# A change to a kernel

A Trainium2 kernel in raw Bass. Each change is traced through the code before it is run; then its result is given, and at the end why.

## The inputs

From the reference program:

~~~python
D_MODEL = 1024
BATCH = 1
SEQ = 1024
DEPTH = 2
DEC_BATCH = 1
DEC_SEQ = 32
PAST_LEN = 256
CHUNK = 64
N_MIXERS = 2
N_GDN_LAYERS = (DEPTH + 1) // 2
N_MLSTM_LAYERS = DEPTH // 2
GDN_HEADS = 8
GDN_DK = 128
GDN_DV = 128
GDN_KW = GDN_HEADS * GDN_DK
GDN_VW = GDN_HEADS * GDN_DV
GDN_QKV = 2 * GDN_KW + GDN_VW
GDN_IN = GDN_QKV + GDN_VW + 2 * GDN_HEADS
CONV_W = 4
DT_MIN = 1e-3
DT_MAX = 0.1
ML_HEADS = 8
ML_DK = 64
ML_DV = 128
ML_KW = ML_HEADS * ML_DK
ML_VW = ML_HEADS * ML_DV
ML_IN = 2 * ML_KW + 2 * ML_VW + 2 * ML_HEADS
FFN_HIDDEN = ((-(-8 * D_MODEL // 3)) + 255) // 256 * 256
RMS_EPS = 1e-6
L2_EPS = 1e-6
NEG = -1e30
kernel_name = "hybrid_gdn_mlstm_streaming_step"
_drawn_inputs = setup_inputs
def setup_inputs(seed: int = 0) -> dict:
    key = jax.random.key(seed)
    ks = jax.random.split(key, 24)
    f32 = jnp.float32
    NG, NM = N_GDN_LAYERS, N_MLSTM_LAYERS
    def nrm(k, shape, s):
        return s * jax.random.normal(k, shape, f32)
    dt = jnp.exp(jax.random.uniform(ks[10], (NG, GDN_HEADS), f32, math.log(DT_MIN), math.log(DT_MAX)))
    return {
        "x_prompt": nrm(ks[0], (BATCH, SEQ, D_MODEL), 1.0),
        "x_sample": nrm(ks[1], (DEC_BATCH, DEC_SEQ, D_MODEL), 1.0),
        "state_gdn_conv": nrm(ks[2], (NG, DEC_BATCH, CONV_W - 1, GDN_QKV), 1.0),
        "state_gdn_S": nrm(ks[3], (NG, DEC_BATCH, GDN_HEADS, GDN_DK, GDN_DV), 0.1),
        "state_mlstm_C": nrm(ks[4], (NM, DEC_BATCH, ML_HEADS, ML_DK, ML_DV), 0.3),
        "state_mlstm_n": nrm(ks[5], (NM, DEC_BATCH, ML_HEADS, ML_DK), 0.3),
        "state_mlstm_m": nrm(ks[6], (NM, DEC_BATCH, ML_HEADS), 1.0),
        "norm_mix": 1.0 + nrm(ks[7], (DEPTH, D_MODEL), 0.01),
        "gdn_w_in": nrm(ks[8], (NG, D_MODEL, GDN_IN), D_MODEL ** -0.5),
        "gdn_conv_w": nrm(ks[9], (NG, CONV_W, GDN_QKV), CONV_W ** -0.5),
        "gdn_a_log": jnp.log(jax.random.uniform(ks[11], (NG, GDN_HEADS), f32, 1.0, 16.0)),
        "gdn_dt_bias": dt + jnp.log(-jnp.expm1(-dt)),
        "gdn_norm": 1.0 + nrm(ks[12], (NG, GDN_DV), 0.01),
        "gdn_w_out": nrm(ks[13], (NG, GDN_VW, D_MODEL), GDN_VW ** -0.5),
        "ml_w_in": nrm(ks[14], (NM, D_MODEL, ML_IN), D_MODEL ** -0.5),
        "ml_b_i": nrm(ks[15], (NM, ML_HEADS), 0.1),
        "ml_b_f": 3.0 + nrm(ks[16], (NM, ML_HEADS), 0.5),
        "ml_norm": 1.0 + nrm(ks[17], (NM, ML_VW), 0.01),
        "ml_w_out": nrm(ks[18], (NM, ML_VW, D_MODEL), ML_VW ** -0.5),
        "norm_ffn": 1.0 + nrm(ks[19], (DEPTH, D_MODEL), 0.01),
        "ffn_w_gu": nrm(ks[20], (DEPTH, D_MODEL, 2 * FFN_HIDDEN), D_MODEL ** -0.5),
        "ffn_w_down": nrm(ks[21], (DEPTH, FFN_HIDDEN, D_MODEL), FFN_HIDDEN ** -0.5),
        "norm_final": 1.0 + nrm(ks[22], (D_MODEL,), 0.01),
    }
def setup_inputs(seed=0):
    import zlib
    import numpy as np
    out = dict(_drawn_inputs(seed))
    spreads = {}
    factors = {'gdn_norm': 5.902, 'ml_norm': 8.0, 'norm_ffn': 4.747, 'norm_final': 5.652}
    for name, (base, spread) in spreads.items():
        noise = np.random.default_rng([zlib.crc32(name.encode()), seed]).standard_normal(out[name].shape)
        drawn = base * np.exp(spread * noise) if base else spread * noise
        out[name] = __import__('jax').numpy.asarray(drawn.astype(out[name].dtype))
    for name, factor in factors.items():
        out[name] = (out[name] * factor).astype(out[name].dtype)
    return out
~~~

## The kernel

This version passes the check below. Parts that the changes do not touch are left out, as marked.

~~~python
import math
from contextlib import ExitStack
import concourse.bass as bass
from concourse import mybir
ALU = mybir.AluOpType
ACT = mybir.ActivationFunctionType
AX = mybir.AxisListType
F32 = mybir.dt.float32
F32R = mybir.dt.float32r
BF16 = mybir.dt.bfloat16
P = 128
PROMPT = 1024
# ... lines 13 to 23 left out
TILES = 9
BATCHES = 3
HIST = 3
TAPS = 4
GCOL = PROMPT + HIST
CW = GCOL + SAMPLE
# ... lines 30 to 35 stand in the diff
def tile_cols(c):
    start = c * P if c < TILES - 1 else GCOL
# ... lines 38 to 40 left out
def semaphores(nc, ctx, tag, again=False):
    made = []
    def sem(name):
        if again:
            made.append(nc.alloc_semaphore(name=f"{tag}_{name}"))
            return made[-1]
        return ctx.enter_context(nc.semaphore(f"{tag}_{name}"))
    def zero():
        if made:
            nc.clear_and_free_semaphores(made)
# ... lines 51 to 61 left out
class WeightStream:
    def __init__(self, nc, tk, ctx, sem, name, ring, stages=2):
        self.nc, self.ring, self.stages, self.one = nc, ring, stages, tk.one
        buf = lambda s, *a: ctx.enter_context(nc.sbuf_tensor(f"{name}_{s}", *a))
# ... lines 66 to 80 left out
    def split(self, pool, j, stage_slot, landed_count, ring_slot, halves=(0, 1)):
        nc = self.nc
        pool.wait_ge(self.landed[stage_slot], landed_count)
        for h in halves:
# ... lines 85 to 87 left out
            nc.gpsimd.tensor_tensor(hi, st, one, ALU.mult).then_inc(self.hi_done, 1)
# ... lines 89 to 94 left out
class Norm:
# ... lines 96 to 98 left out
        self.nc, self.tk, self.gain, self.slots, self.r = nc, tk, gain, slots, r
# ... lines 100 to 119 left out
    def scalar(self, act):
        nc, tk, r = self.nc, self.tk, self.r
# ... lines 122 to 134 left out
        def high(n):
            for i, half in enumerate(self.HALVES):
                act.wait_ge(self.h_done, 2 * n + i + 1)
                nc.scalar.copy(tk.hi[:, half, unit_cols(n)], self.slot(n)[:, half]).then_inc(self.hi_done, 1)
# ... lines 139 to 151 left out
        nc, tk = self.nc, self.tk
# ... lines 153 to 176 left out
def norm_phase(nc, tk, gain, tag):
    with ExitStack() as ctx:
        sem = semaphores(nc, ctx, tag)
        buf = lambda s, *a: ctx.enter_context(nc.sbuf_tensor(f"{tag}_{s}", *a))
# ... lines 181 to 183 left out
        block = ctx.enter_context(nc.Block())
# ... lines 185 to 203 left out
def ffn_phase(nc, tk, gain, w_gu, w_down, tag):
    TURN = FB // 2
    B = 6
    U = 4 * NU + NU * KB
    ps, x = tk.ps, tk.x
    with ExitStack() as ctx:
        sem = semaphores(nc, ctx, tag)
        buf = lambda s, *a: ctx.enter_context(nc.sbuf_tensor(f"{tag}_{s}", *a))
        ws = WeightStream(nc, tk, ctx, sem, tag, B)
# ... lines 213 to 234 left out
        block = ctx.enter_context(nc.Block())
# ... lines 236 to 262 left out
        def _(pe):
            norm.tensor(pe)
            with pe.Fori(0, TURN) as t:
                for b in range(4):
                    ws.wait_ready(pe, t * B + b)
# ... lines 268 to 279 left out
                ws.wait_ready(pe, t * B + 5)
# ... lines 281 to 291 left out
        def _(act):
            norm.scalar(act)
            with act.Fori(0, TURN) as t:
                for j in range(2):
# ... lines 296 to 299 left out
                    for n in range(NU):
                        act.wait_ge(hid_done, t * 6 + (j * NU + NU + n + 1))
                        act.wait_ge(unit_done, t * U + U)
                        nc.scalar.copy(hid_hi[:, j, n], hid[:, n]).then_inc(hi_done, 1)
        @block.vector
        def _(dve):
            norm.vector(dve)
            with dve.Fori(0, TURN) as t:
                for j in range(2):
                    for n in range(NU):
# ... lines 310 to 312 left out
                        nc.vector.tensor_tensor(hid[:, n], silu[:, n], ps[:, NU + n, 0:UNIT],
                                                ALU.mult).then_inc(hid_done, 1)
# ... lines 315 to 317 left out
                for n in range(NU):
                    for m in range(KB):
                        dve.wait_ge(unit_done, t * U + (U + 4 * NU + n * KB + m + 1))
                        dve.wait_ge(added, t * (NU * KB) + 4)
                        nc.vector.tensor_tensor(x[:, m, unit_cols(n)], x[:, m, unit_cols(n)],
                                                ps[:, DOWN[m % 4], 0:UNIT], ALU.add).then_inc(added, 1)
def load_phase(nc, tk, x_prompt, x_sample):
    ps, x = tk.ps, tk.x
    with ExitStack() as ctx:
        sem = semaphores(nc, ctx, "load")
        buf = lambda s, *a: ctx.enter_context(nc.sbuf_tensor(f"load_{s}", *a))
        rows = buf("rows", [P, 3, D], F32)
        landed = [sem(f"rows_landed{s}") for s in range(3)]
        made, turned, copied = sem("constants_made"), sem("turned"), sem("copied")
        block = ctx.enter_context(nc.Block())
# ... lines 333 to 341 left out
        @block.gpsimd
        def _(pool):
            n = 0
            def step(op):
                nonlocal n
                n += 1
                op.then_inc(made, 1)
                pool.wait_ge(made, n)
# ... lines 350 to 353 left out
            step(nc.gpsimd.affine_select(out=tk.ident[:], in_=tk.ones[:], compare_op=ALU.is_equal, fill=0.0,
                                         base=0, pattern=[[1, P]], channel_multiplier=-1))
            step(nc.gpsimd.affine_select(out=tk.upto[:], in_=tk.ones[:], compare_op=ALU.is_ge, fill=0.0,
                                         base=0, pattern=[[1, P]], channel_multiplier=-1))
            step(nc.gpsimd.memset(tk.later_neg[:], 0.0))
# ... lines 359 to 368 stand in the diff
                step(nc.gpsimd.affine_select(out=view[:, :, 1], in_=view[:, :, 1], compare_op=ALU.is_ge, fill=0.0,
                                             base=s - 1, pattern=[[2 * s, blocks], [0, s]], channel_multiplier=-1))
        @block.tensor
        def _(pe):
            pe.wait_ge(made, 5)
            for c in range(TILES):
                pe.wait_ge(landed[c % 3], 16 * (c // 3 + 1))
                for half in range(2):
                    if c >= 2:
                        pe.wait_ge(copied, 2 * (c - 2) + half + 1)
                    for k in range(4):
                        mm = pe.transpose(ps[:, (c % 2) * 2 + half, k * P:k * P + size(c)],
                                          rows[0:size(c), c % 3, (half * 4 + k) * P:(half * 4 + k + 1) * P],
                                          tk.ident[0:size(c), 0:size(c)])
# ... lines 383 to 388 stand in the diff
                    src = ps[:, (c % 2) * 2 + half].rearrange("p (k t) -> p k t", k=4)[:, :, 0:size(c)]
                    nc.vector.tensor_copy(x[:, half * 4:half * 4 + 4, c * P:c * P + size(c)], src).then_inc(copied, 1)
            dve.wait_ge(copied, 2 * TILES)
def store_phase(nc, tk, gain, y_prompt, y_sample):
    ps, x = tk.ps, tk.x
    H = KB // 2
    with ExitStack() as ctx:
        sem = semaphores(nc, ctx, "store")
        buf = lambda s, *a: ctx.enter_context(nc.sbuf_tensor(f"store_{s}", *a))
# ... lines 398 to 404 left out
        block = ctx.enter_context(nc.Block())
# ... lines 406 to 409 left out
        def turn_back(engine, copy, half):
# ... lines 411 to 478 left out
def out_phase(nc, tk, w_out, tag):
    ps, x = tk.ps, tk.x
    with ExitStack() as ctx:
        sem = semaphores(nc, ctx, tag)
        buf = lambda s, *a: ctx.enter_context(nc.sbuf_tensor(f"{tag}_{s}", *a))
# ... lines 484 to 489 left out
        block = ctx.enter_context(nc.Block())
# ... lines 491 to 510 left out
        def _(act):
            for n in range(NU):
                nc.scalar.copy(tk.hi[:, :, unit_cols(n)], x[:, :, unit_cols(n)]).then_inc(hi_done, 1)
# ... lines 514 to 531 left out
        def _(dve):
# ... lines 533 to 537 left out
            with dve.Fori(0, KB // 2) as t:
                for b in range(2):
                    for n in range(NU):
                        dve.wait_ge(unit_done, t * 6 + (6 + 3 * b + n + 1))
                        cols = x[:, bass.ds(t * 2 + b, 1), unit_cols(n)].rearrange("p a t -> p (a t)")
                        nc.vector.tensor_tensor(cols, cols, ps[:, 3 * b + n, 0:UNIT],
                                                ALU.add).then_inc(added, 1)
def gdn_phase(nc, tk, a):
    ps = tk.ps
    B = 4
    U = B * NU
    w_in = a["gdn_w_in"][0].rearrange("(k p) f -> p k f", p=P)
    def fill(r, l, place):
# ... lines 551 to 565 left out
    NQ = 5
    with ExitStack() as ctx:
        sem = semaphores(nc, ctx, "gdn", again=True)
        buf = lambda s, *a: ctx.enter_context(nc.sbuf_tensor(f"gdn_{s}", *a))
# ... lines 570 to 583 left out
        hg = buf("head_gates", [P, NQ + 1, TILES], F32)
# ... lines 585 to 587 left out
        exp_d = buf("exp_d", [P, BATCHES, P], F32)
        mt = buf("mt", [P, BATCHES, P], F32)
# ... lines 590 to 595 stand in the diff
        v_tok = buf("v_tok", [P, 2, BATCHES, P], F32)
        y = buf("y", [P, P], F32)
# ... lines 598 to 601 left out
        def load(sp, t, ahead, b):
            ws.load(sp, t * B + (ahead * B + b), b % 2, w_in[:, :, bass.ds(t * P + (ahead * P + b * D), P)])
# ... lines 604 to 611 left out
        osq_done, oss_done, oln_done, ors_done = sem("osq_done"), sem("oss_done"), sem("oln_done"), sem("ors_done")
        prep_done, expd_done, e_done, gam_done = sem("prep_done"), sem("expd_done"), sem("e_done"), sem("gam_done")
# ... lines 614 to 619 stand in the diff
        s_in, s_out, s_init = sem("state_landed"), sem("state_stored"), sem("state_zeroed")
        o_normed, final_done = sem("o_normed"), sem("final_done")
        block = ctx.enter_context(nc.Block())
        @block.sync
        def _(sp):
# ... lines 625 to 633 left out
            def head(t, ahead):
                for b in range(1, B) if ahead >= 1 else ():
# ... lines 636 to 646 left out
            for b in range(1, B):
# ... lines 648 to 659 left out
        @block.gpsimd
        def _(pool):
# ... lines 662 to 664 left out
            def weights(t, ahead, b, halves):
                if 0 in halves and (b >= 2 or ahead >= 1):
# ... lines 667 to 683 stand in the diff
                                weights(t, k, b, (half,))
            weights(0, 0, 0, (0, 1))
            pool.wait_ge(pro.ab_done, NU)
            for b in range(1, B):
# ... lines 688 to 693 left out
        @block.tensor
        def _(pe):
            def piece(t, n, only_third=None):
                u, k = n // KB, n % KB
                b, cols = u // NU, unit_cols(u % NU)
                if n % (NU * KB) == 0:
                    ws.wait_ready(pe, t * B + b)
# ... lines 701 to 718 left out
            def prepare(t, r, pieces):
                if r > 0:
                    pe.wait_ge(tok_done, t * 6 + 2 * r)
                for i in range(BATCHES):
                    mm = pe.matmul(ps[:, 2, i * P:(i + 1) * P],
                                   hg[:, NQ, 3 * r + i:3 * r + i + 1].to_broadcast([P, P]), tk.upto[:],
                                   start=True, stop=True)
# ... lines 726 to 732 stand in the diff
                                       start=True, stop=True)
                    mm.then_inc(prep_done, 1)
                for i in range(BATCHES):
                    mm = pe.transpose(ps[:, 5, i * P:(i + 1) * P], qkv[:, 1, tile_cols(3 * r + i)], tk.ident[:])
                mm.then_inc(prep_done, 1)
                pieces(r, 0, "P")
                pe.wait_ge(expd_done, t * 3 + (r + 1))
                pe.wait_ge(e_done, t * 3 + (r + 1))
                for i in range(BATCHES):
# ... lines 742 to 763 stand in the diff
                for i in range(BATCHES):
                    mm = pe.matmul(ps[:, 5, i * P:(i + 1) * P], wz[:, i], z[:, par, 1, i], start=True, stop=True)
                mm.then_inc(pz_done, 1)
                pieces(r, l, "B")
            def chain_step(t, r, s):
                par, i = r % 2, s // 3
                c = 3 * r + i
                g = c // 8
                if s % 3 == 0:
# ... lines 773 to 775 left out
                    elif c < 8:
# ... lines 777 to 782 left out
                elif s % 3 == 1:
                    pe.wait_ge(y_done, t * 9 + (c + 1))
                    pe.matmul(ps[:, 6, P:2 * P], z[:, par, 1, i], y[:], start=True, stop=True).then_inc(chain, 1)
# ... lines 786 to 793 left out
            def head(t, more, past):
                n = 0
                def pieces(r, l, place):
                    nonlocal n
                    for _ in range(fill(r, l, place) if more else 0):
                        piece(t + 1, n)
                        n += 1
# ... lines 801 to 803 left out
                for r in range(BATCHES + 1):
                    if r < BATCHES:
                        prepare(t, r, pieces)
                    for l in range(LEVELS):
                        if r < BATCHES:
                            join_w(t, r, l)
                        pieces(r, l, "A")
                        if r > 0 and 2 * l < 9:
                            chain_step(t, r - 1, 2 * l)
                        if r < BATCHES:
                            join_z(t, r, l, pieces)
                        else:
                            pieces(r, l, "B")
                        if r > 0 and 2 * l + 1 < 9:
                            chain_step(t, r - 1, 2 * l + 1)
# ... lines 819 to 826 stand in the diff
                            o_sums(t - 1, u)
                pieces(BATCHES, 0, "T")
# ... lines 829 to 843 left out
            for g in range(2):
                pe.transpose(ps[0:R, g, 0:P], tails[:, g].rearrange("p f h -> p (f h)"), tk.ident[:]).then_inc(tails_turned, 1)
        @block.scalar
        def _(act):
            def evacuate(t, u, first):
# ... lines 849 to 851 left out
                if b == 3:
                    dst = tk.x[:, bass.ds(t, 1), unit_cols(n)].rearrange("p a t -> p (a t)")
                    act.sem_inc(ws.act_checked, 1)
                    nc.scalar.copy(dst, src).then_inc(evacuated, 1)
# ... lines 856 to 861 left out
                if n < NU - 1:
                    nc.scalar.copy(raw[:, b % 2, start:start + UNIT], src).then_inc(evacuated, 1)
                else:
                    cut = PROMPT - n * UNIT
                    nc.scalar.copy(raw[:, b % 2, start:start + cut], src[:, 0:cut])
                    nc.scalar.copy(raw[:, b % 2, PROMPT + 2 * HIST:], src[:, cut:]).then_inc(evacuated, 1)
# ... lines 868 to 903 left out
            def prepare(t, r, pieces):
# ... lines 905 to 907 left out
                if r > 0:
                    act.wait_ge(made, t * 9 + 3 * r)
# ... lines 910 to 915 left out
                par = r % 2
                for i in range(BATCHES):
                    op = nc.scalar.mul(k_tail[:, par, i], ps[:, 5, i * P:(i + 1) * P],
                                       hg[:, 3, 3 * r + i:3 * r + i + 1])
                op.then_inc(tok_done, 1)
                pieces(r, 0, "P")
# ... lines 922 to 930 stand in the diff
                    act.wait_ge(chain, t * 27 + (3 * c + 2))
                    nc.scalar.copy(v_new[:], ps[:, 6, P:2 * P]).then_inc(vn_done, 1)
                elif s % 3 == 2:
# ... lines 934 to 937 left out
                    nc.scalar.copy(o[:, c * P:c * P + w], ps[:, 7, 0:w]).then_inc(o_done, 1)
            def head(t, more, past):
                n = 0
                def pieces(r, l, place):
                    nonlocal n
                    for _ in range(fill(r, l, place) if more else 0):
                        if n % KB == KB - 1:
                            evacuate(t + 1, n // KB, False)
                        n += 1
                nc.scalar.preload_act_table_set("natural_log_exp_and_others")
                act.wait_ge(cols_taken, t + 1)
                for r in range(BATCHES + 1):
                    if r < BATCHES:
                        prepare(t, r, pieces)
                    for l in range(LEVELS):
                        if r < BATCHES:
                            copy_w(t, r, l)
# ... lines 955 to 960 stand in the diff
                        if r == 2 and 1 <= l < 1 + NU:
# ... lines 962 to 1007 left out
        def _(dve):
# ... lines 1009 to 1015 left out
            def convolve(h, ch, tap):
                src, slot = raw[:, ch % 2], ch % 2
                out = conv[:, ch] if ch < 2 else qkv[:, 2, 0:CW]
                if tap == 0:
# ... lines 1020 to 1027 left out
                    nc.vector.tensor_scalar(out, src[:, 0:CW], hw[:, ch:ch + 1], None,
                                            ALU.mult).then_inc(conv_steps, 1)
                    return
                dve.wait_ge(conv_steps, h * 9 + (3 * ch + tap))
                nc.vector.scalar_tensor_tensor(
                    out=out, in0=src[:, tap:tap + CW], scalar=hw[:, tap * 3 + ch:tap * 3 + ch + 1],
                    in1=out, op0=ALU.mult, op1=ALU.add).then_inc(conv_done if tap == TAPS - 1 else conv_steps, 1)
            def scale(h, i):
                cols = slice(i % 3 * CU, (i % 3 + 1) * CU)
                dve.wait_ge(rs_done, h * 6 + (i + 1))
                nc.vector.tensor_tensor(qkv[:, i // 3, cols], conv[:, i // 3, cols], rs[:, i % 2],
                                        ALU.mult).then_inc(unit_len, 1)
            def prepare(t, r):
                par = r % 2
                dve.wait_ge(prep_done, t * 15 + (5 * r + 1))
                for i in range(BATCHES):
                    c = 3 * r + i
                    op = nc.vector.scalar_tensor_tensor(out=gam[:, i], in0=ps[:, 2, i * P:(i + 1) * P],
                                                        scalar=hg[:, 1, c:c + 1], in1=tk.later_neg[:],
                                                        op0=ALU.subtract, op1=ALU.add)
# ... lines 1048 to 1062 stand in the diff
                dve.wait_ge(expd_done, t * 3 + (r + 1))
                if r < 2:
                    op = nc.vector.tensor_tensor(qd[:, par].rearrange("p i c -> p (i c)"),
                                                 qkv[:, 0, 3 * r * P:(3 * r + 3) * P],
                                                 exp_d[:].rearrange("p i c -> p (i c)"), ALU.mult)
                else:
                    for i in range(BATCHES):
# ... lines 1070 to 1089 stand in the diff
                c = 3 * r + i
                g = c // 8
                if s % 3 == 0:
                    dve.wait_ge(chain, t * 27 + (3 * c + 1))
                    dve.wait_ge(tok_done, t * 6 + (2 * r + 2))
                    nc.vector.scalar_tensor_tensor(out=y[:], in0=ps[:, 6, 0:P], scalar=hg[:, 2, c:c + 1],
                                                   in1=v_tok[:, par, i], op0=ALU.mult, op1=ALU.add).then_inc(y_done, 1)
                elif s % 3 == 2:
                    dve.wait_ge(chain, t * 27 + (3 * c + 3))
                    dve.wait_ge(s_done, t * 9 + c) if c else dve.wait_ge(s_init, t + 1)
                    nc.vector.scalar_tensor_tensor(out=state[:, g], in0=state[:, g], scalar=hg[:, 4, c:c + 1],
                                                   in1=ps[:, 6, 2 * P:3 * P], op0=ALU.mult, op1=ALU.add).then_inc(s_done, 1)
            def finish(t, n):
                dve.wait_ge(ors_done, t * 3 + (n + 1))
                cols = o[:, unit_cols(n)]
                nc.vector.scalar_tensor_tensor(out=cols, in0=cols, scalar=gain[:, 0:1], in1=o_work[n],
                                               op0=ALU.mult, op1=ALU.mult).then_inc(o_normed, 1)
# ... lines 1107 to 1109 left out
                nc.vector.tensor_tensor(dst, dst, cols, ALU.mult).then_inc(final_done, 1)
            def head(t, more, past):
                for r in range(BATCHES + 1):
                    if r < BATCHES:
                        prepare(t, r)
                    for l in range(LEVELS):
                        if r > 0 and 2 * l < 9:
                            chain_step(t, r - 1, 2 * l)
                        if r < BATCHES:
                            join(t, r, l)
                        for u in O_FINISH[l] if r == 0 and past else ():
                            finish(t - 1, u)
                        if r > 0 and 2 * l + 1 < 9:
                            chain_step(t, r - 1, 2 * l + 1)
# ... lines 1124 to 1157 left out
def gdn_prologue(nc, tk, sem, buf, a, w_in, ws, gates, conv_w, hist, gain, raw, qkv, rows, ab_t):
    ps = tk.ps
# ... lines 1160 to 1167 left out
    step = sem("p_gate_steps")
    H = HEADS
    def sync(sp):
# ... lines 1171 to 1174 left out
        sp.dma_start(rate[:], a["gdn_a_log"].to_broadcast([P, H])).then_inc(small_in, 16)
        sp.dma_start(dtb[:], a["gdn_dt_bias"].to_broadcast([P, H])).then_inc(small_in, 16)
    def gpsimd(pool):
# ... lines 1178 to 1183 left out
        nc.gpsimd.tensor_tensor(ws.hi[:, 1, :, 0:2 * H], st,
                                tk.one[:][:, :, None].to_broadcast([P, KB, 2 * H]), ALU.mult).then_inc(w_hi, 1)
# ... lines 1186 to 1191 left out
    def tensor(pe):
# ... lines 1193 to 1199 left out
        pe.transpose(ps[:, 7, 0:R], rows[0:R, 0], tk.ident[0:R, 0:R]).then_inc(turned, 1)
        pe.transpose(ps[:, 7, R:R + RH], rows[0:RH, 1], tk.ident[0:RH, 0:RH]).then_inc(turned, 1)
# ... lines 1202 to 1225 left out
    def vector(dve):
        def after(n):
# ... lines 1228 to 1238 left out
        nc.vector.tensor_tensor(tmp[:, 0], ab[:, :, 0:H], dtb[:][:, None, :].to_broadcast([P, TILES, H]),
                                ALU.add).then_inc(step, 1)
# ... lines 1241 to 1243 left out
        nc.vector.scalar_tensor_tensor(out=tmp[:, 1], in0=tmp[:, 3], scalar=-2.0, in1=tmp[:, 0],
                                       op0=ALU.mult, op1=ALU.add).then_inc(step, 1)
        after(7)
        nc.vector.tensor_tensor(tmp[:, 0], tmp[:, 3], tmp[:, 1], ALU.add).then_inc(step, 1)
        after(9)
        nc.vector.scalar_tensor_tensor(out=gates[:, 5], in0=tmp[:, 0], scalar=-1.0,
                                       in1=rate[:][:, None, :].to_broadcast([P, TILES, H]),
                                       op0=ALU.mult, op1=ALU.mult).then_inc(step, 1)
        after(10)
        nc.vector.tensor_scalar(gates[:, 5, TILES - 1], gates[:, 5, TILES - 1],
                                tk.upto[:, SAMPLE - 1:SAMPLE], None, ALU.mult).then_inc(step, 1)
        after(12)
        nc.vector.tensor_scalar(tmp[:, 3], tmp[:, 2], 1.0, -1.0, ALU.add, ALU.mult).then_inc(step, 1)
# ... lines 1257 to 1259 left out
        nc.vector.tensor_scalar(gates[:, 0, TILES - 1], gates[:, 0, TILES - 1],
                                tk.upto[:, SAMPLE - 1:SAMPLE], None, ALU.mult).then_inc(step, 2)
# ... lines 1262 to 1264 left out
        nc.vector.scalar_tensor_tensor(out=gates[:, 3].rearrange("p c h -> p (c h)"),
                                       in0=gates[:, 1].rearrange("p c h -> p (c h)"), scalar=-1.0,
                                       in1=ps[:, 7, 0:TILES * H], op0=ALU.mult, op1=ALU.add).then_inc(step, 1)
        after(21)
        nc.vector.tensor_scalar(gates[:, 2], tmp[:, 0], -1.0, None, ALU.mult).then_inc(step, 1)
# ... lines 1270 to 1274 left out
def mlstm_phase(nc, tk, a):
    ps = tk.ps
    B = 3
# ... lines 1278 to 1281 left out
    NQ = 5
    with ExitStack() as ctx:
        sem = semaphores(nc, ctx, "ml", again=True)
        buf = lambda s, *sh: ctx.enter_context(nc.sbuf_tensor(f"ml_{s}", *sh))
# ... lines 1286 to 1291 left out
        hg = buf("head_gates", [P, NQ + 1, TILES], F32)
# ... lines 1293 to 1305 left out
        def load(sp, t, ahead, b):
            if b == 0:
                ws.wait_stage(sp, t * B + ahead * B)
# ... lines 1309 to 1319 left out
        floor_done, tok_done, made = sem("floor_done"), sem("tok_done"), sem("p_and_q_made")
# ... lines 1321 to 1326 left out
        block = ctx.enter_context(nc.Block())
# ... lines 1328 to 1387 left out
        def _(pe):
# ... lines 1389 to 1430 left out
            def chunk(t, r, i):
                par, c = r % 2, 3 * r + i
# ... lines 1433 to 1458 left out
            def head(t, more):
                n = 0
                def pieces(count):
                    nonlocal n
                    for _ in range(count if more else 0):
                        piece(t + 1, n)
                        n += 1
# ... lines 1466 to 1486 left out
        def _(act):
# ... lines 1488 to 1508 left out
            def prepare(t, r, pieces):
                par = r % 2
# ... lines 1511 to 1538 left out
            def head(t, more):
                n = 0
                def pieces(count):
                    nonlocal n
                    for _ in range(count if more else 0):
                        if n % 3 == 2:
                            evacuate(t + 1, n // 3, False)
                        n += 1
# ... lines 1547 to 1581 left out
        def _(dve):
            def take(dst, src):
                return nc.vector.tensor_scalar(dst, src, 1.0, None, ALU.mult)
            def prepare(t, r):
                par = r % 2
# ... lines 1587 to 1601 left out
                nc.vector.tensor_tensor(qs[0:MDK, par].rearrange("p i c -> p (i c)"),
                                        qkv[0:MDK, 0, 3 * r * P:(3 * r + 3) * P],
                                        q_scale[0:MDK].rearrange("p i c -> p (i c)"), ALU.mult).then_inc(made, 1)
            def chunk(t, r, i):
                par, c = r % 2, 3 * r + i
# ... lines 1607 to 1613 left out
                nc.vector.scalar_tensor_tensor(out=part, in0=ps[:, 7, 0:P], scalar=-1.0, in1=floor[:, par, i],
                                               op0=ALU.mult, op1=ALU.max).then_inc(negative_done, 1)
# ... lines 1616 to 1626 left out
            def head(t, more):
# ... lines 1628 to 1646 left out
                for n in range(NU):
                    dve.wait_ge(ss_done, t * 3 + (n + 1))
                    dve.wait_ge(den2_done, t + 1)
                    nc.vector.tensor_tensor(rs[:, n], ps[:, 6 + n % 2, 0:UNIT], den[:, unit_cols(n)],
                                            ALU.add).then_inc(v_done, 1)
# ... lines 1652 to 1654 left out
                for n in range(NU):
                    dve.wait_ge(rs_done, t * 3 + (n + 1))
                    cols = num[:, unit_cols(n)]
                    nc.vector.scalar_tensor_tensor(out=cols, in0=cols, scalar=hgain[:, 0:1], in1=rs[:, n],
                                                   op0=ALU.mult, op1=ALU.mult).then_inc(o_normed, 1)
# ... lines 1660 to 1662 left out
                    nc.vector.tensor_tensor(dst, dst, cols, ALU.mult).then_inc(final_done, 1)
# ... lines 1664 to 1670 left out
def mlstm_prologue(nc, tk, sem, buf, a, w_in, ws, gates, gain, m_end, qkv, v_tok, ab_t, full_rows):
    ps = tk.ps
# ... lines 1673 to 1683 left out
    ab_done, ab_copied, step = sem("p_if_done"), sem("p_if_copied"), sem("p_steps")
    flat = lambda t: t.rearrange("p c h -> p (c h)")
    def sync(sp):
        sp.dma_start(ws.stage[:, 2, :, 0:2 * H], w_in[:, :, 3 * D:3 * D + 2 * H]).then_inc(w_landed, 16)
        sp.dma_start(gain[:], a["ml_norm"][0].rearrange("(h p) -> p h", p=P), allow_slow_non_contiguous=True).then_inc(small_in, 16)
        sp.dma_start(bias_i[:], a["ml_b_i"].to_broadcast([P, H])).then_inc(small_in, 16)
        sp.dma_start(bias_f[:], a["ml_b_f"].to_broadcast([P, H])).then_inc(small_in, 16)
        sp.dma_start(m_end[:, 1], a["state_mlstm_m"][0].to_broadcast([P, H])).then_inc(small_in, 16)
    def gpsimd(pool):
# ... lines 1693 to 1698 left out
        nc.gpsimd.tensor_tensor(ws.hi[:, 2, :, 0:2 * H], st,
                                tk.one[:][:, :, None].to_broadcast([P, KB, 2 * H]), ALU.mult).then_inc(w_hi, 1)
# ... lines 1701 to 1710 left out
    def tensor(pe):
# ... lines 1712 to 1730 left out
        pe.transpose(ps[0:R, 6, 0:P], flat(gates[:, 0]), tk.ident[:]).then_inc(step, 1)
        yield
        pe.wait_ge(step, 24)
        pe.transpose(ps[:, 7, 0:R], rows[:, 1], tk.ident[0:R, 0:R]).then_inc(step, 1)
# ... lines 1735 to 1747 left out
    def vector(dve):
# ... lines 1749 to 1779 left out
        for c in range(TILES):
# ... lines 1781 to 1784 left out
            do(n, tt, m_next, last[:, c], end[:, c], ALU.add); n += 1
# ... lines 1786 to 1789 left out
        do(55, tt, gates[:, 2], gates[:, 1], b[:], ALU.add)
        do(56, ts, gates[:, 3], gates[:, 3], MDK ** -0.5, None, ALU.mult)
# ... lines 1792 to 1794 left out
    pro.vector, pro.w_split, pro.ab_done, pro.step = vector, w_split, ab_done, step
    return pro
def build_trunk(nc, a):
    with ExitStack() as ctx:
        buf = lambda s, *sh: ctx.enter_context(nc.sbuf_tensor(s, *sh))
        tk = Trunk()
        tk.ps = ctx.enter_context(nc.psum_tensor("ps", [P, 8, 512], F32))
# ... lines 1802 to 1808 stand in the diff
        load_phase(nc, tk, a["x_prompt"], a["x_sample"])
        norm_phase(nc, tk, a["norm_mix"][0], "norm0")
# ... lines 1811 to 1840 left out
~~~

## The check

Each version is built for the chip and then run in the instruction-level simulator with its race detector on. The run must end, and the outputs must be finite and agree with the reference within bounds. A version can fail by a data race, a semaphore race, a deadlock, NaN or inf, wrong values, a read of memory that it has not written, or a refusal by the build. The simulator fills memory that was never written with NaN and refuses most reads of bytes that still belong to an earlier tile.

## Change 1, to the kernel above

~~~diff
--- before.py
+++ after.py
@@ -30,6 +30,8 @@
 CPAD = GCOL + P
 CU = CW // NU
 LEVELS = 7
+SOLVED = 3
+SOLVE = 1 << SOLVED
 RMS_EPS = 1e-6
 L2_EPS = 1e-6
 NEG = -1e30
@@ -359,10 +361,23 @@
             step(nc.gpsimd.affine_select(out=tk.later_neg[:], in_=tk.later_neg[:], compare_op=ALU.is_ge, fill=NEG,
                                          base=0, pattern=[[1, P]], channel_multiplier=-1))
             step(nc.gpsimd.memset(tk.joins[:], 0.0))
-            for l in range(LEVELS):
+            blocks8 = lambda t: t.rearrange("p (b c) -> p b c", b=P // SOLVE)
+            def from_block(t):
+                step(nc.gpsimd.affine_select(out=t, in_=t, compare_op=ALU.is_ge, fill=0.0,
+                                             base=0, pattern=[[-SOLVE, P // SOLVE], [0, SOLVE]], channel_multiplier=1))
+            step(nc.gpsimd.memset(tk.block[:], 1.0))
+            from_block(blocks8(tk.block[:]))
+            step(nc.gpsimd.affine_select(out=blocks8(tk.block[:]), in_=blocks8(tk.block[:]), compare_op=ALU.is_ge, fill=0.0,
+                                         base=SOLVE - 1, pattern=[[SOLVE, P // SOLVE], [0, SOLVE]], channel_multiplier=-1))
+            after = blocks8(tk.joins[:, 0])
+            step(nc.gpsimd.memset(after, 1.0))
+            from_block(after)
+            step(nc.gpsimd.affine_select(out=after, in_=after, compare_op=ALU.is_ge, fill=0.0,
+                                         base=-1, pattern=[[SOLVE, P // SOLVE], [1, SOLVE]], channel_multiplier=-1))
+            for l in range(SOLVED, LEVELS):
                 s = 1 << l
                 blocks = P // (2 * s)
-                view = tk.joins[:, l].rearrange("p (b h c) -> p b h c", b=blocks, h=2)
+                view = tk.joins[:, l - SOLVED + 1].rearrange("p (b h c) -> p b h c", b=blocks, h=2)
                 step(nc.gpsimd.memset(view[:, :, 1], 1.0))
                 step(nc.gpsimd.affine_select(out=view[:, :, 1], in_=view[:, :, 1], compare_op=ALU.is_ge, fill=0.0,
                                              base=0, pattern=[[-2 * s, blocks], [0, s]], channel_multiplier=1))
@@ -383,6 +398,8 @@
                     mm.then_inc(turned, 1)
         @block.vector
         def _(dve):
+            dve.wait_ge(made, 5)
+            nc.vector.tensor_reduce(tk.sel[:], tk.ident[:].rearrange("p (b i) -> p i b", i=SOLVE), op=ALU.add, axis=AX.X)
             for c in range(TILES):
                 for half in range(2):
                     dve.wait_ge(turned, 2 * c + half + 1)
@@ -590,6 +607,11 @@
         mt_l = buf("mt_level", [P, 2, BATCHES, P], F32)
         wz = buf("wz", [P, BATCHES, P], F32)
         z = buf("z", [P, 2, 2, BATCHES, P], F32)
+        within = buf("within", [P, BATCHES, SOLVE], F32)
+        spread = buf("spread", [P, BATCHES, SOLVE + 1, SOLVE], F32)
+        rate8 = buf("rate8", [P, BATCHES, SOLVE], F32)
+        coef = buf("coef", [P, BATCHES, SOLVE, SOLVE], F32)
+        acc = buf("acc", [P, BATCHES, SOLVE], F32)
         att = buf("att", [P, 2, BATCHES, P], F32)
         qd = buf("qd", [P, 2, BATCHES, P], F32)
         k_tail = buf("k_tail", [P, 2, BATCHES, P], F32)
@@ -614,6 +636,7 @@
         made = sem("att_mt_qd_done")
         tok_done = sem("tok_done")
         level_masked, z_first, z_done = sem("level_masked"), sem("z_first_done"), sem("z_done")
+        solve, spread_done, z_turned, z_copied = sem("solve_steps"), sem("spread_done"), sem("z_turned"), sem("z_copied")
         wz_done, wz_copied, pz_done = sem("wz_done"), sem("wz_copied"), sem("pz_done")
         chain, y_done, vn_done, o_done, s_done = (sem("chain"), sem("y_done"), sem("vn_done"), sem("o_done"),
                                                   sem("s_done"))
@@ -667,17 +690,22 @@
                     pool.wait_ge(unit_done, t * U + (ahead * U + NU * (b - 1)))
                 ws.split(pool, t * B + (ahead * B + b), b % 2, t * 32 + (ahead * 32 + b // 2 * 16 + 16), b % 2, halves)
             def mask(t, r, l):
-                i = r * LEVELS + l
-                pool.wait_ge(made, t * 9 + 3 * r + 3)
-                if r > 0 or l >= 2:
-                    pool.wait_ge(wz_done, t * 21 + (i - 1))
+                i = max(l - SOLVED + 1, 0)
+                if i == 0:
+                    pool.wait_ge(made, t * 9 + 3 * r + 1)
+                    pool.wait_ge(wz_done, t * 12 + 4 * r)
+                elif i == 2:
+                    pool.wait_ge(solve, t * 30 + (10 * r + 1))
+                elif i > 2:
+                    pool.wait_ge(wz_done, t * 12 + (4 * r + i - 2))
                 nc.gpsimd.tensor_tensor(mt_l[:, i % 2], mt[:],
-                                        tk.joins[:, l][:, None, :].to_broadcast([P, BATCHES, P]),
+                                        tk.joins[:, i][:, None, :].to_broadcast([P, BATCHES, P]),
                                         ALU.mult).then_inc(level_masked, 1)
             def head(t, ahead):
                 for r in range(BATCHES):
                     for l in range(LEVELS):
-                        mask(t, r, l)
+                        for m in {0: (0, 3), 2: (4,), 3: (5,), 4: (6,)}.get(l, ()):
+                            mask(t, r, m)
                         for first, k, b in ((2, 1, 1), (LEVELS + 1, 1, 2), (2 * LEVELS, 1, 3), (2 * LEVELS + 4, 2, 0)):
                             half = r * LEVELS + l - first
                             if half in (0, 1) and ahead >= k:
@@ -726,7 +754,7 @@
                 mm.then_inc(prep_done, 1)
                 for bank, ch in ((3, 1), (4, 0)):
                     if r > 0 and bank == 4:
-                        pe.wait_ge(z_done, t * 24 + 8 * r)
+                        pe.wait_ge(z_done, t * 15 + 5 * r)
                     for i in range(BATCHES):
                         cols = tile_cols(3 * r + i)
                         mm = pe.matmul(ps[:, bank, i * P:(i + 1) * P], qkv[:, 1, cols], qkv[:, ch, cols],
@@ -742,22 +770,35 @@
                     mm = pe.transpose(ps[:, 2, i * P:(i + 1) * P], qkv[:, 2, tile_cols(3 * r + i)], tk.ident[:])
                 mm.then_inc(prep_done, 1)
             def join_w(t, r, l):
-                par, i = r % 2, r * LEVELS + l
-                pe.wait_ge(level_masked, t * 21 + (i + 1))
-                pe.wait_ge(z_first, t * 18 + (r * 6 + l)) if l else pe.wait_ge(z_done, t * 24 + (r * 8 + 1))
+                par, step = r % 2, l - SOLVED
                 if l == 0:
-                    pe.wait_ge(made, t * 9 + (3 * r + 3))
+                    pe.wait_ge(spread_done, t * 3 + (r + 1))
+                    pe.matmul(ps[:, 3, 0:BATCHES * (SOLVE + 1) * SOLVE], tk.block[:],
+                              spread[:].rearrange("p c m i -> p (c m i)"), start=True, stop=True).then_inc(z_turned, 1)
+                if step < 0:
+                    return
+                pe.wait_ge(level_masked, t * 15 + (5 * r + step + 2))
+                pe.wait_ge(z_first, t * 9 + (3 * r + step)) if step else pe.wait_ge(z_copied, t * 3 + (r + 1))
                 for i in range(BATCHES):
-                    mm = pe.matmul(ps[:, 3, i * P:(i + 1) * P], mt_l[:, (r * LEVELS + l) % 2, i], z[:, par, 0, i],
+                    mm = pe.matmul(ps[:, 3, i * P:(i + 1) * P], mt_l[:, (step + 1) % 2, i], z[:, par, 0, i],
                                    start=True, stop=True)
                 mm.then_inc(wz_done, 1)
             def join_z(t, r, l, pieces):
-                par, i = r % 2, r * LEVELS + l
-                pe.wait_ge(wz_copied, t * 21 + (i + 1))
-                pe.wait_ge(z_done, t * 24 + (r * 8 + l + 1))
-                if l == 0:
+                par, step = r % 2, l - SOLVED
+                if l == SOLVED - 1:
+                    pe.wait_ge(z_done, t * 15 + (5 * r + 1))
+                    pe.wait_ge(made, t * 9 + (3 * r + 3))
+                    for i in range(BATCHES):
+                        mm = pe.transpose(ps[:, 4, i * P:(i + 1) * P], z[:, par, 1, i], tk.ident[:])
+                    mm.then_inc(z_turned, 1)
+                if step < 0:
+                    pieces(r, l, "B")
+                    return
+                pe.wait_ge(wz_copied, t * 12 + (4 * r + step + 1))
+                pe.wait_ge(z_done, t * 15 + (5 * r + step + 1))
+                if step == 0:
                     pe.wait_ge(tok_done, t * 6 + (2 * r + 2))
-                if 0 < l < LEVELS - 1:
+                if l < LEVELS - 1:
                     for i in range(BATCHES):
                         mm = pe.matmul(ps[:, 4, i * P:(i + 1) * P], z[:, par, 1, i], wz[:, i], start=True, stop=True)
                     mm.then_inc(pz_done, 1)
@@ -819,8 +860,8 @@
                         if more and r == BATCHES:
                             if l == 0:
                                 pe.wait_ge(tok_done, t * 6 + 6)
-                                pe.wait_ge(wz_copied, t * 21 + 21)
-                                pe.wait_ge(z_done, t * 24 + 24)
+                                pe.wait_ge(wz_copied, t * 12 + 12)
+                                pe.wait_ge(z_done, t * 15 + 15)
                             for i in SUMS[l]:
                                 sums(t + 1, i)
                         for u in O_SUMS[l] if r == 0 and past else ():
@@ -922,9 +963,13 @@
                 act.wait_ge(prep_done, t * 15 + (5 * r + 5))
                 nc.scalar.copy(v_tok[:, par], ps[:, 2, 0:3 * P].rearrange("p (i c) -> p i c", i=3)).then_inc(tok_done, 1)
             def copy_w(t, r, l):
-                i = r * LEVELS + l
-                act.wait_ge(wz_done, t * 21 + (i + 1))
+                if l < SOLVED:
+                    return
+                act.wait_ge(wz_done, t * 12 + (4 * r + l - SOLVED + 1))
                 nc.scalar.copy(wz[:], ps[:, 3, 0:3 * P].rearrange("p (i c) -> p i c", i=3)).then_inc(wz_copied, 1)
+            def copy_z(t, r):
+                act.wait_ge(z_turned, t * 6 + (2 * r + 2))
+                nc.scalar.copy(z[:, r % 2, 0], ps[:, 4, 0:3 * P].rearrange("p (i c) -> p i c", i=3)).then_inc(z_copied, 1)
             def chain_step(t, r, s):
                 c = 3 * r + s // 3
                 if s % 3 == 1:
@@ -955,6 +1000,8 @@
                         pieces(r, l, "A")
                         if r > 0 and 2 * l < 9:
                             chain_step(t, r - 1, 2 * l)
+                        if r < BATCHES and l == SOLVED - 1:
+                            copy_z(t, r)
                         pieces(r, l, "B")
                         if r > 0 and 2 * l + 1 < 9:
                             chain_step(t, r - 1, 2 * l + 1)
@@ -1048,15 +1095,15 @@
                 op.then_inc(e_done, 1)
                 if r == 2:
                     dve.wait_ge(chain, t * 27 + 9)
-                for i in range(BATCHES):
-                    c = 3 * r + i
-                    op = nc.vector.tensor_scalar(z[:, par, :, i], tk.ident[:][:, None, :].to_broadcast([P, 2, P]),
-                                                 hg[:, 0, c:c + 1], -1.0, ALU.mult, ALU.mult)
-                op.then_inc(z_done, 1)
+                minus_beta = hg[:, 0, 3 * r:3 * r + 3][:, :, None].to_broadcast([P, BATCHES, SOLVE])
+                sel = tk.sel[:][:, None, :].to_broadcast([P, BATCHES, SOLVE])
+                nc.vector.tensor_tensor(spread[:, :, SOLVE], sel, minus_beta, ALU.mult)
+                nc.vector.scalar_tensor_tensor(out=acc[:], in0=sel, scalar=-1.0, in1=minus_beta,
+                                               op0=ALU.mult, op1=ALU.mult)
                 dve.wait_ge(gam_done, t * 3 + (r + 1))
                 dve.wait_ge(prep_done, t * 15 + (5 * r + 3))
                 if r > 0:
-                    dve.wait_ge(level_masked, t * 21 + 7 * r)
+                    dve.wait_ge(level_masked, t * 15 + 5 * r)
                 grid = lambda bank: ps[:, bank, 0:3 * P].rearrange("p (i c) -> p i c", i=3)
                 nc.vector.tensor_tensor(mt[:], grid(3), gam[:], ALU.mult).then_inc(made, 1)
                 nc.vector.tensor_tensor(att[:, par], grid(4), gam[:], ALU.mult).then_inc(made, 1)
@@ -1070,20 +1117,46 @@
                         op = nc.vector.tensor_tensor(qd[:, par, i], qkv[:, 0, tile_cols(3 * r + i)], exp_d[:, i], ALU.mult)
                 op.then_inc(made, 1)
             def join(t, r, l):
-                par, i = r % 2, r * LEVELS + l
+                par, step, base = r % 2, l - SOLVED, 10 * r
                 flat = lambda h: z[:, par, h].rearrange("p i c -> p (i c)")
-                dve.wait_ge(z_done, t * 24 + (8 * r + l + 1))
                 if l == 0:
-                    dve.wait_ge(wz_copied, t * 21 + (i + 1))
-                    for j in range(BATCHES):
-                        c = 3 * r + j
-                        op = nc.vector.scalar_tensor_tensor(out=z[:, par, 0, j], in0=wz[:, j], scalar=hg[:, 0, c:c + 1],
-                                                            in1=z[:, par, 0, j], op0=ALU.mult, op1=ALU.add)
-                    op.then_inc(z_first, 1)
-                elif l < LEVELS - 1:
-                    dve.wait_ge(pz_done, t * 36 + (12 * r + 2 * l))
+                    dve.wait_ge(level_masked, t * 15 + (5 * r + 1))
+                    nc.vector.tensor_reduce(within[:], mt_l[:, 0].rearrange("p c (b i) -> p c i b", i=SOLVE),
+                                            op=ALU.add, axis=AX.X).then_inc(solve, 1)
+                    dve.wait_ge(solve, t * 30 + (base + 1))
+                    nc.vector.tensor_tensor(spread[:, :, 0:SOLVE],
+                                            within[:][:, :, None, :].to_broadcast([P, BATCHES, SOLVE, SOLVE]),
+                                            tk.sel[:][:, None, :, None].to_broadcast([P, BATCHES, SOLVE, SOLVE]),
+                                            ALU.mult).then_inc(spread_done, 1)
+                elif l == 1:
+                    of_block = ps[:, 3, 0:BATCHES * (SOLVE + 1) * SOLVE].rearrange("p (c m i) -> p c m i", c=BATCHES, i=SOLVE)
+                    dve.wait_ge(z_turned, t * 6 + (2 * r + 1))
+                    nc.vector.tensor_copy(rate8[:], of_block[:, :, SOLVE]).then_inc(solve, 1)
+                    dve.wait_ge(solve, t * 30 + (base + 2))
+                    nc.vector.tensor_tensor(coef[:], of_block[:, :, 0:SOLVE],
+                                            rate8[:][:, :, None, :].to_broadcast([P, BATCHES, SOLVE, SOLVE]),
+                                            ALU.mult).then_inc(solve, 1)
+                    for m in range(SOLVE - 1):
+                        dve.wait_ge(solve, t * 30 + (base + m + 3))
+                        for j in range(BATCHES):
+                            op = nc.vector.scalar_tensor_tensor(out=acc[:, j, m + 1:], in0=coef[:, j, m, m + 1:],
+                                                                scalar=acc[:, j, m:m + 1], in1=acc[:, j, m + 1:],
+                                                                op0=ALU.mult, op1=ALU.add)
+                        op.then_inc(solve, 1)
+                elif l == 2:
+                    dve.wait_ge(solve, t * 30 + (base + 10))
+                    nc.vector.tensor_tensor(z[:, par, 1].rearrange("p c (b i) -> p c b i", i=SOLVE),
+                                            acc[:][:, :, None, :].to_broadcast([P, BATCHES, P // SOLVE, SOLVE]),
+                                            tk.block[:].rearrange("p (b i) -> p b i", i=SOLVE)[:, None].to_broadcast(
+                                                [P, BATCHES, P // SOLVE, SOLVE]), ALU.mult).then_inc(z_done, 1)
+                if step < 0:
+                    return
+                dve.wait_ge(z_done, t * 15 + (5 * r + step + 1))
+                if l < LEVELS - 1:
+                    dve.wait_ge(z_copied, t * 3 + (r + 1))
+                    dve.wait_ge(pz_done, t * 21 + (7 * r + 2 * step + 1))
                     nc.vector.tensor_tensor(flat(0), flat(0), ps[:, 4, 0:3 * P], ALU.subtract).then_inc(z_first, 1)
-                dve.wait_ge(pz_done, t * 36 + (12 * r + min(2 * l + 1, 12)))
+                dve.wait_ge(pz_done, t * 21 + (7 * r + min(2 * step + 2, 7)))
                 nc.vector.tensor_tensor(flat(1), flat(1), ps[:, 5, 0:3 * P], ALU.subtract).then_inc(z_done, 1)
             def chain_step(t, r, s):
                 par, i = r % 2, s // 3
@@ -1802,7 +1875,8 @@
         tk.x_dram = nc.dram_tensor("x_kept", (P, KB, TOK), F32).ap()
         tk.ones, tk.ident, tk.upto = buf("ones", [P, P], F32), buf("ident", [P, P], F32), buf("upto", [P, P], F32)
         tk.later_neg = buf("later_neg", [P, P], F32)
-        tk.joins = buf("joins", [P, LEVELS, P], BF16)
+        tk.joins = buf("joins", [P, LEVELS - SOLVED + 1, P], BF16)
+        tk.block, tk.sel = buf("block", [P, P], F32), buf("sel", [P, SOLVE], F32)
         tk.eps, tk.one, tk.log_dk = buf("eps", [P, 1], F32), buf("one", [P, 1], F32), buf("log_dk", [P, 1], F32)
         tk.hi, tk.lo = buf("act_hi", [P, KB, TOK], F32R), buf("act_lo", [P, KB, TOK], F32R)
         tk.x = buf("x", [P, KB, TOK], F32)
~~~

### Trace

1. The diff, hunk by hunk.
   - Constants `SOLVED = 3`, `SOLVE = 8`.
   - `load_phase`, Pool: builds `tk.block` and `tk.joins[:, 0]`; level masks move to `joins[:, 1..4]`.
   - `load_phase`, DVE: `tensor_reduce` writes `tk.sel`.
   - New buffers `within`, `spread`, `rate8`, `coef`, `acc`. New semaphores `solve`, `spread_done`, `z_turned`, `z_copied`.
   - Pool `mask`: five masks per r, `mt_l` slots i % 2.
   - PE `prepare`, `join_w`, `join_z` and the r == 3 waits: banks 3, 4, 5, with counts 12, 15, 21.
   - ACT: `copy_w` skips l < 3; new `copy_z` from bank 4.
   - DVE `prepare`: writes `spread[:, :, 8]` and `acc`. DVE `join`: the 8x8 solve at l = 0, 1, 2, then steps 0 to 3.
   - `build_trunk`: `joins` is [P, 5, P]; `block` and `sel` are added.

2. Masks. `from_block` keeps p - 8b >= 0, and the next select keeps 7 + 8b - p >= 0, so `block` is block diagonal. `after` keeps 8b + c - p - 1 >= 0, a strictly later column inside the block. Levels 3 to 6 fill `joins[:, 1]` to `joins[:, 4]`, inside shape 5. `sel[p, i]` is the sum over b of `ident[p, 8b + i]`, which is 1 at i = p % 8. Its wait `made, 5` is the count PE already uses for `ident`. These are sound.

3. Arithmetic. `within[m, i]` holds the block's entry of `mt`. `spread` times `block` gives every partition in a block all 8 rows, and row 8 gives `hg[:, 0]` per i. `coef` is their product. `acc` starts at the negated `hg[:, 0]` on the diagonal, as the old z did, and grows by `acc[i] += coef[m, i] * acc[m]` for m = 0..6. That is forward substitution, and z half 1 is `acc` under `block`. Half 0 is its transpose. Values fit. The output 3 * 9 * 8 = 216 fp32 fits bank 3.

4. Counts per r. `solve`: 1 (reduce), 2 (`rate8`), 3 (`coef`), then 4 to 10; the m loop waits 3 to 9 and l == 2 waits 10, so 30 per head. `z_done`: 1 + 4 = 5, so 15. `z_first`: 3, so 9. `wz_done` and `wz_copied`: 4, so 12. `pz_done`: 2 + 2 + 2 + 1 = 7, so 21. `z_turned`: 2, so 6. `level_masked`: 5, so 15. All agree with the multipliers.

5. Are the `mt_l` slots safe? Masks 0 and 1 follow `wz_done 4r`, which covers the previous batch's readers of both slots. Mask 2 rewrites slot 0 after `solve 10r+1`, so after the reduce. Mask 3 waits `4r+1`, the reader of slot 1; mask 4 waits `4r+2`, the reader of slot 0. `level_masked` at step 0 needs 2 and at step 3 needs 5. Closed.

6. Banks. Bank 3: the spread matmul follows `spread_done`, which DVE gives after its `mt` read; the next write, `join_w` step 0, waits `z_copied`, behind `rate8` and `coef`. Bank 4: the transposes wait `made 3r+3`, after the `att` read, and pz at step 0 comes after `z_copied`. Bank 5 at step 0 waits `tok_done 2r+2`. No collision appears.

7. The old z write in DVE `prepare` also gave `z_done`, the first thing PE's `join_w` at l == 0 needed. Now PE waits `spread_done, t * 3 + (r + 1)`, which comes from `join` rather than `prepare`. Can both queues reach it? Trip r = 0, t = 0: PE runs `prepare`, then waits `spread_done >= 1`. DVE runs `prepare(0, 0)` and, with r = 0, skips `chain_step`, then `join(0, 0, 0)`. That needs `level_masked >= 1`, from mask 0 after `made >= 1`. `spread_done` becomes 1 and PE goes on. The remaining levels of r = 0 use only the counts in step 4.

8. Trip r = 1, l = 0. The PE body reads `join_w(t, r, l)`, `pieces(r, l, "A")`, then `if r > 0 and 2 * l < 9: chain_step(t, r - 1, 2 * l)`. So PE stands in `join_w(0, 1, 0)` at `spread_done >= 2` before issuing `chain_step(0, 0, 0)`.
   The DVE body reads `if r > 0 and 2 * l < 9: chain_step(t, r - 1, 2 * l)` and only then `join(t, r, l)`. In `chain_step(0, 0, 0)`, c = 0 and s % 3 == 0, so DVE stands at `dve.wait_ge(chain, t * 27 + (3 * c + 1))`, that is `chain >= 1`. The second increment of `spread_done` lies in `join(0, 1, 0)`, behind that wait.

9. Could `chain` reach 1 otherwise? Part of PE's s % 3 == 0 branch is left out, but this wait guards `ps[:, 6, 0:P]`, the chain product. The s % 3 == 1 step itself increments `chain`, and ACT expects 3c + 2 after it. The count of 27 per head is three for each of nine chunks, so the first increment belongs to PE's `chain_step(0, 0, 0)`. The printed PE work between head start and this point (`prepare`, `join_w`, `join_z` at r = 0) increments no `chain`. At t = 0 no earlier head supplies one.

10. Could DVE pass the wait? A wait stands in its in-order stream, and the Trainium skill's PSUM page gives VectorE a strict FIFO. Only LDWEIGHTS may be pulled ahead on TensorE, per the TensorE page; its matmuls stay in program order, so the chain matmul cannot overtake the spread matmul. Before the change, `join_w` at l = 0 needed `z_done 8r+1` and `made 3r+3`, both from DVE `prepare`, ahead of the chain step. The new dependency closes a cycle: PE waits DVE's `join`, and DVE waits PE's `chain_step`.

11. Other places, briefly. `acc` and `spread[:, :, 8]` carry no increment, but later DVE completions in the same FIFO that are waited on cover them. Pool's second half for b = 1 now sits behind `wz_done >= 1`; whether PE needs it earlier depends on `fill`, whose lines are left out. New operands have at most three free dimensions and one PSUM tensor input, and no Pool instruction touches PSUM.

12. Weighing. Arithmetic, counts, slots and banks hold. The cycle at t = 0, r = 1, l = 0 depends on no timing and is met before any second batch is solved. The forecast is that the run stops there, with PE waiting for `spread_done` and DVE waiting for `chain`.

Verdict before the run: it deadlocks (chance of passing: 4 in 100).

### Result

The version deadlocked.

~~~text
DeadlockException: Deadlock detected!
simulate(): machine quiescent with 24 timeline(s) still parked — deadlock:
  core 0 I-1450: parked on SemWait { wait: SyncWait { sync_type: semaphore, id: 163, ant_name: Some("gdn_spread_done"), wait_mode: sem_ge_imm, wait_value: Some(2), wait_reg: None }, receive_overhead_ns: 29 }
  core 0 I-3162: parked on SemWait { wait: SyncWait { sync_type: semaphore, id: 169, ant_name: Some("gdn_chain"), wait_mode: sem_ge_imm, wait_value: Some(2), wait_reg: None }, receive_overhead_ns: 8 }
  core 0 I-4079: parked on SemWait { wait: SyncWait { sync_type: semaphore, id: 169, ant_name: Some("gdn_chain"), wait_mode: sem_ge_imm, wait_value: Some(1), wait_reg: None }, receive_overhead_ns: 11 }
[cut]
~~~

## Trying a fix

Steps 8 and 10 found it: I-1450 is PE at `gdn_spread_done` 2, I-4079 DVE at `gdn_chain` 1; I-3162, at `gdn_chain` 2, is ACT downstream. The message is cut. DVE must run `join` before `chain_step` at l == 0, matching PE's order; later levels need no swap.

~~~diff
--- before.py
+++ after.py
@@ -1187,7 +1187,9 @@
                         prepare(t, r)
                     for l in range(LEVELS):
+                        if r < BATCHES and l == 0:
+                            join(t, r, l)
                         if r > 0 and 2 * l < 9:
                             chain_step(t, r - 1, 2 * l)
-                        if r < BATCHES:
+                        if r < BATCHES and l > 0:
                             join(t, r, l)
                         for u in O_FINISH[l] if r == 0 and past else ():
~~~

At r = 1, `join(0, 1, 0)` needs `level_masked` 6; mask 0 gives it after `made` 4 and `wz_done` 4, none behind the chain. `spread_done` 2 then frees PE, and `chain` 1 follows. No count changes, and `spread` was read before `z_turned` let the previous batch proceed. Remaining risks are Pool's later weight halves against left-out `fill`, and a race or wrong value in the solve that the stop hid. Both look smaller than the fault removed. Chance of passing: 84 in 100.

The patched version passed the check.

The run confirms that the cycle is gone and that no further fault shows in the simulator; the patched version was not run on a chip. The patch cures the fault and keeps the 8x8 solve. It gives up no freedom that DVE had at l = 0: PE's `chain_step` stands behind its `join_w`, which waited for a Pool mask before the change too, so DVE's `chain_step` never ran ahead of that mask. "DVE must" is too strong: PE could issue the spread matmul after `chain_step`, at the head of `join_z`.

## Why change 1 failed

Two in-order queues that each wait for a step the other issues later can never proceed. The code's call orders and waits decide this, with the skill pages' strict FIFO on VectorE and TensorE matmuls in program order. Before the change, `join_w` at l = 0 needed DVE's `z_done` and `made` from `prepare`, ahead of DVE's chain step, and a Pool mask behind `made`. A chip would hang too (not run).

The trace in hindsight. The forecast was right, by the real cause. Steps 8 to 10 decided it.

Step 7 is false where it calls `z_done` "the first thing PE's `join_w` at l == 0 needed": the old code first waited `level_masked`, for i + 1 = 7r + 1, then `z_done`, 8r + 1. The cycle does not depend on it. Its last sentence is also false: the remaining levels at r = 0 wait on `made`, `tok_done` and `z_copied` as well, which step 4 does not count. The cycle does not rest on that either.

The counts 10, 5, 3, 4, 7, 2 and 5 per r recount correctly. Step 9 inferred the first `chain` increment from left-out lines; DVE's parked wait settles that it had not come. The doubt about `fill` in step 11 is settled only for the simulator, by the patched version, which keeps that Pool order. No second fault showed.

To carry over. When a change makes one engine wait for another engine's step in an interleaved software pipeline, write both engines' call orders side by side for the first iteration where the older stage also runs, here r = 1, and check that the two producing steps do not each lie behind their own engine's wait for the other. One of them may. The same holds for a longer cycle through further engines.
